# A change to a kernel

A Trainium2 kernel in raw Bass. Each change is traced through the code before it is run; then its result is given, and at the end why.

## The inputs

From the reference program:

~~~python
D_MODEL = 1024
BATCH = 1
SEQ = 1024
DEPTH = 1
CHUNK = 64
QUERY_BLOCK = 128
FOX_HEAD_DIM = 64
N_FOX_HEADS = (D_MODEL // 2) // FOX_HEAD_DIM
D_FOX = N_FOX_HEADS * FOX_HEAD_DIM
GDN_HEAD_DIM = 128
N_GDN_HEADS = (D_MODEL // 2) // GDN_HEAD_DIM
D_GDN = N_GDN_HEADS * GDN_HEAD_DIM
D_MIX = D_FOX + D_GDN
CONV_K = 4
D_FF = 4 * D_MODEL
EPS = 1e-6
PROJ_SIZES = (D_FOX, D_FOX, D_FOX, N_FOX_HEADS, D_GDN, D_GDN, D_GDN, N_GDN_HEADS, N_GDN_HEADS, D_GDN)
D_PROJ = sum(PROJ_SIZES)
kernel_name = "fox_gdn_hymba_sandwich_block"
_drawn_inputs = setup_inputs
def setup_inputs(seed: int = 0) -> dict:
    key = jax.random.key(seed)
    ks = jax.random.split(key, 16)
    f32 = jnp.float32
    def gain(k, n):
        return 1.0 + 0.1 * jax.random.normal(k, (n,), f32)
    x = jax.random.normal(ks[0], (BATCH, SEQ, D_MODEL), f32)
    pre_mix_norm = gain(ks[1], D_MODEL)
    w_in = jax.random.normal(ks[2], (D_MODEL, D_PROJ), f32) * D_MODEL ** -0.5
    fox_f_bias = 3.0 + 0.5 * jax.random.normal(ks[3], (N_FOX_HEADS,), f32)
    fox_out_norm = gain(ks[4], FOX_HEAD_DIM)
    gdn_conv_w = jax.random.normal(ks[5], (CONV_K, 3 * D_GDN), f32) * CONV_K ** -0.5
    gdn_a_log = jnp.log(jax.random.uniform(ks[6], (N_GDN_HEADS,), f32, 1.0, 16.0))
    dt = jnp.exp(jax.random.uniform(ks[7], (N_GDN_HEADS,), f32, np.log(1e-3), np.log(1e-1)))
    gdn_dt_bias = dt + jnp.log(-jnp.expm1(-dt))
    gdn_out_norm = gain(ks[8], GDN_HEAD_DIM)
    w_out = jax.random.normal(ks[9], (D_MIX, D_MODEL), f32) * D_MIX ** -0.5
    post_mix_norm = gain(ks[10], D_MODEL)
    pre_mlp_norm = gain(ks[11], D_MODEL)
    w_up = jax.random.normal(ks[12], (D_MODEL, D_FF), f32) * D_MODEL ** -0.5
    w_down = jax.random.normal(ks[13], (D_FF, D_MODEL), f32) * D_FF ** -0.5
    post_mlp_norm = gain(ks[14], D_MODEL)
    return {"x": x, "pre_mix_norm": pre_mix_norm, "w_in": w_in, "fox_f_bias": fox_f_bias,
            "fox_out_norm": fox_out_norm, "gdn_conv_w": gdn_conv_w, "gdn_a_log": gdn_a_log,
            "gdn_dt_bias": gdn_dt_bias, "gdn_out_norm": gdn_out_norm, "w_out": w_out,
            "post_mix_norm": post_mix_norm, "pre_mlp_norm": pre_mlp_norm, "w_up": w_up,
            "w_down": w_down, "post_mlp_norm": post_mlp_norm}
def setup_inputs(seed=0):
    import zlib
    import numpy as np
    out = dict(_drawn_inputs(seed))
    spreads = {}
    factors = {}
    for name, (base, spread) in spreads.items():
        noise = np.random.default_rng([zlib.crc32(name.encode()), seed]).standard_normal(out[name].shape)
        drawn = base * np.exp(spread * noise) if base else spread * noise
        out[name] = __import__('jax').numpy.asarray(drawn.astype(out[name].dtype))
    for name, factor in factors.items():
        out[name] = (out[name] * factor).astype(out[name].dtype)
    return out
~~~

## The kernel

This version passes the check below. Parts that the changes do not touch are left out, as marked.

~~~python
from contextlib import ExitStack
import concourse.bass as bass
from concourse import mybir
F32 = mybir.dt.float32
F32R = mybir.dt.float32r
BF16 = mybir.dt.bfloat16
ALU = mybir.AluOpType
ACT = mybir.ActivationFunctionType
AX_X = mybir.AxisListType.X
P = 128
SEQ = 1024
D = 1024
KT = D // P
NT = SEQ // P
# ... lines 15 to 17 left out
CHUNK = 128
NCHUNK = SEQ // CHUNK
FOX_HEADS, FOX_DIM = 8, 64
GDN_HEADS, GDN_DIM = 4, 128
D_GDN = GDN_HEADS * GDN_DIM
D_FOX = FOX_HEADS * FOX_DIM
TAPS = 4
EPS = 1e-6
LEVELS = 7
LOWEST = -3.0e38
# ... lines 28 to 39 left out
PAIR_KINDS = [("FV", 0), ("GZ", 0), ("GQ", 0), ("FQ", 0), ("GK", 0), ("FK", 0), ("GV", 0),
              ("FV", 2), ("GQ", 2), ("GZ", 2), ("GK", 2), ("FQ", 2), ("GV", 2), ("FK", 2)]
NPAIR = len(PAIR_KINDS)
CONV_KIND = {"GQ": 0, "GK": 1, "GV": 2}
def pair_is_conv(f):
    return PAIR_KINDS[f][0] in CONV_KIND
CONV_PAIRS = [f for f in range(NPAIR) if pair_is_conv(f)]
# ... lines 47 to 52 stand in the diff
    return {name: n + 1 for n, name in enumerate(names)}
HEAD_PREP = [
# ... lines 55 to 69 left out
FOX_TILES = [(h, hh, qb) for h in range(GDN_HEADS) for hh in range(2) for qb in range(NT)]
NFT = len(FOX_TILES)
FOX_CHUNKS = [(i, c) for i, (_, _, qb) in enumerate(FOX_TILES) for c in range(qb // 4 + 1)]
FOX_CHUNK = {c: n for n, c in enumerate(FOX_CHUNKS)}
NFC = len(FOX_CHUNKS)
def last_chunk(i):
    return FOX_CHUNK[(i, FOX_TILES[i][2] // 4)]
PHASE, LAST_PHASE, FOX_START = 90.0, 34.0, 8.0
PLAN = {"pe": [], "act": [], "dve": [], "pool": [], "sp": []}
def at(engine, time, *item):
    PLAN[engine].append((time, item))
# ... lines 81 to 85 left out
        h, what, g, lev = name
        at("pe", t, "fill", name)
        if what in ("k", "q"):
# ... lines 89 to 100 left out
        if what in ("knT", "kbT", "qnT"):
# ... lines 102 to 109 left out
        if what in ("v", "z", "k", "q", "fv") and g == 1 and h + 1 < GDN_HEADS:
# ... lines 111 to 113 left out
def plan_scan(h):
    length = PHASE if h + 1 < GDN_HEADS else LAST_PHASE
    for c in range(NCHUNK):
        t = (h + 1) * PHASE + (c + 0.3) * length / NCHUNK
        last = h == GDN_HEADS - 1
# ... lines 119 to 126 left out
        if last:
# ... lines 128 to 130 left out
            at("pool", t + 1.0, "z", h)
        if c % 4 == 3:
# ... lines 133 to 139 stand in the diff
    total, share = sum(fox_weight(i) for i in range(NFT)), 0.87
    starts, done = [], 0.0
    for i in range(NFT + 2):
# ... lines 143 to 145 left out
        done += fox_weight(i) if i < NFT else 2.5
    at("act", FOX_START - 4.0, "k_hi", 0)
    at("dve", FOX_START - 2.6, "k_lo", 0)
    for i in range(NFT):
        b, nxt, end = starts[i], starts[i + 1], starts[i + 2]
        nk = FOX_TILES[i][2] + 1
        n, qb = divmod(i, NT)
        at("pool", b - 3.0, "queries", i)
# ... lines 154 to 160 stand in the diff
        at("dve" if FOX_CHUNK[(i, 0)] % 2 else "act", t + 0.55, "copy", i, 0)
        u = max(nxt + 0.6 * length, t + 1.7)
        if qb >= 4:
# ... lines 164 to 166 left out
        v = max(nxt + 0.92 * length, u + 1.7)
        if qb >= 4:
# ... lines 169 to 187 stand in the diff
plan_fox()
ORDER = {engine: [item for _, item in sorted(items, key=lambda x: x[0])] for engine, items in PLAN.items()}
def numbered_of(engine, *kinds):
    return numbered([item for item in ORDER[engine] if item[0] in kinds])
FILLS = [item[1] for item in ORDER["pe"] if item[0] == "fill"]
FILL = numbered(FILLS)
# ... lines 194 to 204 stand in the diff
    return (6, 7, 5, 4, 3) if f < IN_PRE else (1, 6, 7, 5, 2, 4, 3)
IN_SPLIT_ORDER, IN_UP_ORDER = list(IN_BEFORE), list(IN_BEFORE)
# ... lines 207 to 209 left out
IN_UP, IN_SPLIT = numbered(IN_UP_ORDER), numbered(IN_SPLIT_ORDER)
# ... lines 211 to 218 left out
def in_splits_after(f, i):
    if f + 1 == NPAIR:
        return ()
    count, target = IN_SPLIT[(0, 3)], 0
    for g in range(f + 1):
        for j in in_turns(g):
            count = max(count, target)
            target = IN_SPLIT[(g + 1, j)] if (g + 1, j) not in IN_BEFORE else 0
            if (g, j) == (f, i):
                return IN_SPLIT_ORDER[count:max(count, target)]
# ... lines 229 to 237 left out
def wide(ap, n):
    return ap.unsqueeze(2).to_broadcast([ap.shape[0], ap.shape[1], n])
def stacked(ap, n):
    return ap.unsqueeze(1).to_broadcast([ap.shape[0], n, ap.shape[1]])
def build(nc, x, pre_mix_norm, w_in, fox_f_bias, fox_out_norm, gdn_conv_w, gdn_a_log,
# ... lines 243 to 249 left out
    with ExitStack() as ctx:
        def sem(name):
            return ctx.enter_context(nc.semaphore(name))
        ps = ctx.enter_context(nc.psum_tensor("ps", [P, 8 * 512], F32))
        def banks(first, count=1):
# ... lines 255 to 261 stand in the diff
        ident = const[:, IDENT, :]
        gates_all = placed("gates_all", 143616, [P, 4, GDN_HEADS, NT])
        conv_all = placed("conv_all", 144128, [P, TAPS * 3 * GDN_HEADS])
        fox_norm_row = placed("fox_norm_row", 144320, [P, FOX_DIM])
        gdn_norm_row = placed("gdn_norm_row", 144576, [P, GDN_DIM])
# ... lines 267 to 269 left out
        minus_half = placed("minus_half", 146112, [P, 16])
# ... lines 271 to 316 left out
        SET_AT = (45184, 69760)
# ... lines 318 to 322 left out
        z_tok = [placed(f"z_tok{s}", at + 20480, [P, NT, P]) for s, at in enumerate(SET_AT)]
        mixed_half = [placed(f"mixed_half{s}", at, [P, HT, D]) for s, at in enumerate((94336, 147424))]
        k_split = [placed(f"k_split{s}", 110720 + 4096 * s, [P, SEQ], F32R) for s in range(2)]
        cum_row = [placed(f"cum_row{s}", at, [P, SEQ]) for s, at in enumerate((123008, 118912))]
        probs = [placed(f"probs{s}", 127104 + 4096 * s, [P, SEQ]) for s in range(2)]
# ... lines 328 to 332 left out
        sq_fox = placed("sq_fox", 142464, [P, FOX_DIM])
        sq_gdn = placed("sq_gdn", 142720, [P, P])
        SMALL = 143232
        g_last = [placed(f"g_last{s}", SMALL + 32 * s, [P, NCHUNK]) for s in range(2)]
# ... lines 337 to 348 stand in the diff
        c_raw = {"z": placed("c_raw_z", 163808, [P, SEQ]), "v": placed("c_raw_v", 167904, [P, SEQ]),
                 "k": placed("c_raw_k", 180192, [P, SEQ]), "q": placed("c_raw_q", 184288, [P, SEQ])}
# ... lines 351 to 369 left out
        scan_ps, fox_s, fox_t, fox_o = banks(0), banks(4, 2), banks(6), banks(7)
# ... lines 371 to 380 left out
        def conv_tap(f, s, tap):
            kind, h = PAIR_KINDS[f]
            col = (tap * 3 + CONV_KIND[kind]) * GDN_HEADS + h + s
            return conv_all[:, col:col + 1]
        def mixed_fox(half, h):
            return mixed_half[half][:, :, h * P:(h + 1) * P]
        def mixed_gdn(half, h):
            return mixed_half[half][:, :, D_FOX + h * P:D_FOX + (h + 1) * P]
# ... lines 389 to 421 left out
        masks_ready = sem("masks_ready")
# ... lines 423 to 441 left out
        row_loaded = [sem(f"row_loaded{s}") for s in range(2)]
        filled = sem("filled")
# ... lines 444 to 450 stand in the diff
        state_ready = sem("state_ready")
        o_read = sem("o_read")
        k_hi_ready = sem("k_hi_ready")
        k_lo_ready = sem("k_lo_ready")
        q_hi_ready = sem("q_hi_ready")
# ... lines 456 to 474 stand in the diff
        w_out_lo = sem("w_out_lo")
# ... lines 476 to 482 left out
        I_BT = numbered([(5, 0), (3, 0), (5, 1), (3, 1), (6, 0), (7, 0), (6, 1), (7, 1), (4, 2)])
        BT_PARTS = (slice(0, 3 * P), slice(3 * P, 4 * P), slice(0, 4 * P))
# ... lines 485 to 495 left out
        POST = numbered(POST_ORDER)
# ... lines 497 to 582 left out
        m_turned = sem("m_turned")
# ... lines 584 to 635 left out
        UP, SPLIT = numbered(UP_ORDER), numbered(SPLIT_ORDER)
# ... lines 637 to 692 left out
        NSTEP = len(PASSES) * FP
# ... lines 694 to 722 left out
        def _(sp):
# ... lines 724 to 802 left out
            def load_g_row(h):
                if h >= 1:
                    sp.wait_ge(dve_prep, max(DVE_PREP[("read", (h - 1, what, 1, 0))] for what in "NA"))
                sp.dma_start(decay[:, :, :].rearrange("p t d -> p (t d)"),
                             gate_dram[FOX_HEADS + h:FOX_HEADS + h + 1, :].to_broadcast([P, SEQ])).then_inc(g_row_loaded, 16)
            def load_kk(n):
                h, hh = divmod(n, 2)
# ... lines 810 to 812 left out
                for half in range(2):
                    sp.dma_start(kk_raw[half * FOX_DIM:(half + 1) * FOX_DIM, :], proj_dram[h, KIND_ROW["FK"], hh * FOX_DIM:(hh + 1) * FOX_DIM, :]).then_inc(kk_loaded, 16)
            def load_q2(n):
                h, hh = divmod(n, 2)
# ... lines 817 to 819 left out
                for half in range(2):
                    sp.dma_start(q2[n % 2][half * FOX_DIM:(half + 1) * FOX_DIM, :], proj_dram[h, KIND_ROW["FQ"], hh * FOX_DIM:(hh + 1) * FOX_DIM, :]).then_inc(q2_loaded[n % 2], 16)
            def load_cum(n):
                if n >= 2:
                    sp.wait_ge(fox_max, NT * (n - 1))
# ... lines 825 to 828 left out
                sp.dma_start(cum_row[n % 2][:, :], gate_dram[n:n + 1, :].to_broadcast([P, SEQ])).then_inc(row_loaded[n % 2], 16)
            def load_fox(n):
                load_kk(n)
                load_q2(n)
                load_cum(n)
# ... lines 834 to 840 stand in the diff
            sp.wait_ge(i_lo_ready, len(IN_SPLIT_ORDER))
            sp.wait_ge(i_s_ready, 4 * NPAIR)
# ... lines 843 to 859 left out
            for item in ORDER["sp"]:
                what, n = item[1:]
                if what == "fox":
# ... lines 863 to 986 left out
        def _(act):
# ... lines 988 to 1059 left out
            def post(f, s):
                kind, _ = PAIR_KINDS[f]
# ... lines 1062 to 1106 left out
            for n in range(2):
                act.wait_ge(gate_done, n + 1)
                nc.scalar.activation(gate_y[:, n * HALF:(n + 1) * HALF], gate_ps[:, n * HALF:(n + 1) * HALF], ACT.Identity,
                                     bias=row_bias[:, :]).then_inc(gate_read, 1)
# ... lines 1111 to 1130 left out
            for f in range(NPAIR):
                for n, i in enumerate(in_turns(f)):
# ... lines 1133 to 1140 left out
                    if f == 1 and n == 2:
                        act.wait_ge(gate_dve, 4)
                        nc.scalar.activation(gate_rows[ROW_BETA:ROW_BETA + GDN_HEADS, :], gate_y[ROW_BETA:ROW_BETA + GDN_HEADS, :], ACT.Exp,
                                             scale=-1.0).then_inc(gate_act, 1)
# ... lines 1145 to 1157 left out
            def k_hi(n):
# ... lines 1159 to 1164 left out
                nc.scalar.activation(k_split[n % 2][:, :], kk_raw[:, :], ACT.Copy).then_inc(k_hi_ready, 1)
            def g_last_out(p):
                act.wait_ge(g_row_loaded, 16 * (p + 1))
                if p >= 2:
                    act.wait_ge(state_ready, (p - 1) * (NCHUNK + 1))
                last = decay[:, :, :].rearrange("p t d -> p (t d)")[:, CHUNK - 1::CHUNK]
                nc.scalar.activation(g_last[p % 2][:, :], last, ACT.Exp).then_inc(act_prep, 1)
            def decay_out(p):
                act.wait_ge(pool_prep, POOL_PREP[("decay", p)])
                for t in range(NT):
                    done = nc.scalar.activation(decay[:, t, :], decay[:, t, :], ACT.Exp, bias=gates_all[:, MINUS_G, p, t:t + 1])
                done.then_inc(act_prep, 1)
            def square(name):
                p, what, g, _ = name
# ... lines 1179 to 1182 left out
                nc.scalar.activation((kn if what == "k" else qn)[:, :, :], bank4(FILL[name] - 1), ACT.Square).then_inc(act_prep, 1)
            def read(name):
                p, what, g, _ = name
                s, four = p % 2, slice(4 * g, 4 * g + 4)
                dst = {"fv": v_tok[s][:, four, :], "z": z_tok[s][:, four, :], "knT": knT[:, :, :], "qnT": qnT[:, :, :], "kbT": kbT[:, :, :],
# ... lines 1188 to 1194 stand in the diff
            def p_chunk(i, c):
                n = FOX_CHUNK[(i, c)]
                nb = min(4, FOX_TILES[i][2] + 1 - 4 * c)
                act.wait_ge(fox_turned, n + 1)
                if n >= 2:
                    act.wait_ge(fox_pv, n - 1)
# ... lines 1201 to 1221 stand in the diff
                nc.scalar.activation(mixed_gdn(c // HT, h)[:, c % HT, :], scan_ps[:, 2 * P:3 * P], ACT.Copy).then_inc(o_read, 1)
# ... lines 1223 to 1228 stand in the diff
                                     accum_out=gdn_ss[:, c:c + 1]).then_inc(gdn_square_done, 1)
            def w_hi_part(c):
# ... lines 1231 to 1234 left out
                nc.scalar.activation(big_hi[:, :, c * P:(c + 1) * P], w_out_raw[c % 7][:, :, :], ACT.Copy).then_inc(w_out_hi, 1)
            for item in ORDER["act"]:
                kind, n = item[:2]
# ... lines 1238 to 1244 left out
                    decay_out(n)
                elif kind == "exp":
# ... lines 1247 to 1254 stand in the diff
                    gdn_square(n, item[2])
                elif kind == "k_hi":
# ... lines 1257 to 1260 left out
            def m_hi_part(t):
# ... lines 1262 to 1264 left out
                nc.scalar.activation(m_hi[t % 2][:, :, :], mixed_banks(t).rearrange("p (k m) -> p k m", k=KT), ACT.Copy).then_inc(m_hi_ready, 1)
            def out_square(t):
# ... lines 1267 to 1269 left out
                nc.scalar.activation(y_buf[t % 2][:, :], out_banks(t), ACT.Square, accum_out=o_ss[:, t:t + 1]).then_inc(o_square, 1)
            def x_new_square(t):
                act.wait_ge(x_new_ready, t + 1)
                nc.scalar.activation(y_buf[t % 2][:, :], x_t[t % 2][:, :], ACT.Square, accum_out=o_ss[:, NT + t:NT + t + 1]).then_inc(o_square, 1)
            def h2_out(t):
                act.wait_ge(h2_turned, t + 1)
                if t < HT:
                    cols = slice(t * P, (t + 1) * P)
                    turned = banks(6, 2).rearrange("p (k m) -> p k m", k=KT)
                    nc.scalar.activation(ba_hi[:, :, cols], turned, ACT.Copy).then_inc(h2_hi_ready, 1)
                    nc.scalar.activation(h_raw[:, :, cols], turned, ACT.Copy).then_inc(h2_raw_ready, 1)
                else:
                    cols = slice((t - HT) * P, (t - HT + 1) * P)
                    nc.scalar.activation(h_b22[:, :, cols], banks(7).rearrange("p (k m) -> p k m", k=HK), ACT.Copy).then_inc(h2_raw_ready, 1)
# ... lines 1284 to 1460 left out
        def _(dve):
# ... lines 1462 to 1484 left out
            for t in range(NT):
# ... lines 1486 to 1494 left out
                nc.vector.scalar_tensor_tensor(out=x_n[t % 2][:, :], in0=x_in[t % 6][:, :], scalar=x_rs[:, t:t + 1], in1=pre_row[:, :],
                                               op0=ALU.mult, op1=ALU.mult).then_inc(x_normed, 1)
# ... lines 1497 to 1515 left out
            i_lo(0, 7)
# ... lines 1517 to 1522 stand in the diff
            i_lo(0, 3)
            log_rows = slice(ROW_CUM, ROW_BETA + GDN_HEADS)
            g_rows = slice(ROW_G, ROW_G + GDN_HEADS)
            r_rows = slice(ROW_REST, ROW_REST + GDN_HEADS)
            def gates(n):
# ... lines 1528 to 1532 left out
                elif n == 1:
                    nc.vector.scalar_tensor_tensor(out=gate_y[g_rows, :], in0=gate_y[g_rows, :], scalar=0.0, in1=gate_u[g_rows, :],
                                                   op0=ALU.max, op1=ALU.add).then_inc(gate_dve, 1)
                elif n == 2:
                    dve.wait_ge(gate_dve, 2)
                    nc.vector.tensor_scalar(gate_y[g_rows, :], gate_y[g_rows, :], row_a[g_rows, 1:2], -1.0, ALU.mult, ALU.mult).then_inc(gate_dve, 1)
                elif n == 3:
                    dve.wait_ge(gate_dve, 3)
                    dve.wait_ge(keep_loaded, 16)
                    nc.vector.tensor_tensor_scan(gate_rows[:, :], keep[:, :], gate_y[:, :], 0.0, ALU.mult, ALU.add).then_inc(gate_dve, 1)
                else:
                    dve.wait_ge(gate_dve, 4)
                    by_chunk = gate_rows[g_rows, :].rearrange("p (n c) -> p n c", c=CHUNK)
                    nc.vector.tensor_tensor(gate_rows[r_rows, :].rearrange("p (n c) -> p n c", c=CHUNK),
                                            by_chunk[:, :, CHUNK - 1:CHUNK].to_broadcast([GDN_HEADS, NCHUNK, CHUNK]), by_chunk,
                                            ALU.subtract).then_inc(gate_dve, 1)
            def gates_out(half):
                dve.wait_ge(gate_turned, 2 + half)
# ... lines 1551 to 1608 left out
            def norm_mean(name):
                p, what, g, _ = name
# ... lines 1611 to 1615 left out
            def norm_scale(name):
                p, what, g, _ = name
# ... lines 1618 to 1621 left out
            def k_beta(name):
                p, _, g, _ = name
# ... lines 1624 to 1627 left out
            def read(name):
# ... lines 1629 to 1632 left out
                if what == "v":
                    nc.vector.tensor_tensor(vb[:, g, :, :], src, wide(gates_all[:, BETA, p, four], P), ALU.mult).then_inc(dve_prep, 1)
                elif what in ("N", "A"):
                    dve.wait_ge(act_prep, ACT_PREP[("decay", p)])
                    dst = n_low[:, g, :, :] if what == "N" else a_t[s][:, four, :]
                    nc.vector.tensor_tensor(dst, src, decay[:, four, :], ALU.mult).then_inc(dve_prep, 1)
# ... lines 1639 to 1648 left out
            def p_chunk(i, c):
                n = FOX_CHUNK[(i, c)]
                nb = min(4, FOX_TILES[i][2] + 1 - 4 * c)
                dve.wait_ge(fox_turned, n + 1)
                if n >= 2:
                    dve.wait_ge(fox_pv, n - 1)
                nc.vector.tensor_copy(probs_t[1][:, 0:nb, :], fox_t[:, 0:nb * P].rearrange("p (t d) -> p t d", t=nb)).then_inc(pt_dve, 1)
            def fox_scores(i):
                nk, n = (FOX_TILES[i][2] + 1) * P, i // NT
                dve.wait_ge(fox_scored, i + 1)
                dve.wait_ge(row_loaded[n % 2], 16 * (n // 2 + 1))
# ... lines 1660 to 1679 stand in the diff
            def scan_state(h, c):
                dve.wait_ge(scan_done, h * NCHUNK + c + 1)
                dve.wait_ge(state_ready, h * (NCHUNK + 1) + c + 1)
                nc.vector.scalar_tensor_tensor(out=state[:, :], in0=state[:, :], scalar=g_last[h % 2][:, c:c + 1],
                                               in1=scan_ps[:, P:2 * P], op0=ALU.mult, op1=ALU.add).then_inc(state_ready, 1)
            def state_zero(h):
                if h >= 1:
# ... lines 1687 to 1720 stand in the diff
                    norm_mean(n)
                elif kind == "scale":
# ... lines 1723 to 1727 left out
                elif kind == "max":
# ... lines 1729 to 1738 stand in the diff
                    state_zero(n)
                elif kind == "v_new":
                    scan_v_new(n, item[2])
                elif kind == "state":
# ... lines 1743 to 1750 stand in the diff
                nc.vector.tensor_tensor(m_lo[t % 2][:, :, :], mixed_banks(t).rearrange("p (k m) -> p k m", k=KT), m_hi[t % 2][:, :, :].bitcast(F32),
                                        ALU.subtract).then_inc(m_lo_ready, 1)
            def h2_lo_part(t):
                dve.wait_ge(h2_raw_ready, t + 1)
                cols = slice(t * P, (t + 1) * P)
                nc.vector.tensor_tensor(ba_lo[:, :, cols], banks(6, 2).rearrange("p (k m) -> p k m", k=KT), ba_hi[:, :, cols].bitcast(F32),
                                        ALU.subtract).then_inc(h2_lo_ready, 1)
            def t1_part(t):
                cols = slice((t - HT) * P, (t - HT + 1) * P)
# ... lines 1760 to 1762 left out
            def t3_part(t):
                cols = slice((t - HT) * P, (t - HT + 1) * P)
# ... lines 1765 to 1767 left out
            def out_mean(t, second):
                col = NT * second + t
                dve.wait_ge(o_square, 2 * t + 1 + second)
                nc.vector.tensor_scalar(o_ms[:, col:col + 1], o_ss[:, col:col + 1], 1.0 / D, EPS, ALU.mult, ALU.add).then_inc(o_mean, 1)
            def out_norm(t):
# ... lines 1773 to 1775 left out
                nc.vector.scalar_tensor_tensor(out=y_buf[t % 2][:, :], in0=out_banks(t), scalar=o_rs[:, t:t + 1], in1=post_mix_row[:, :],
                                               op0=ALU.mult, op1=ALU.mult).then_inc(y_done, 1)
# ... lines 1778 to 1930 left out
        def _(pool):
# ... lines 1932 to 1995 left out
            def k_decayed(name):
                p, _, g, _ = name
# ... lines 1998 to 2002 left out
            def k_beta_grown(name):
                p, _, g, _ = name
                pool.wait_ge(filled, FILL[name])
                nc.gpsimd.tensor_tensor(kbg[:, g, :, :], kbg[:, g, :, :], wide(gates_all[:, G_EXP, p, 4 * g:4 * g + 4], P), ALU.mult).then_inc(pool_prep, 1)
            def q_grown(name):
                p, _, g, _ = name
                pool.wait_ge(filled, FILL[name])
                nc.gpsimd.tensor_tensor(qn[:, :, :], qn[:, :, :], wide(gates_all[:, G_EXP, p, 4 * g:4 * g + 4], P), ALU.mult).then_inc(pool_prep, 1)
# ... lines 2011 to 2022 left out
            def queries(i):
                n, qb = i // NT, i % NT
                if n >= 0 and qb == 0:
# ... lines 2026 to 2028 left out
                src = q2[n % 2][:, qb * P:(qb + 1) * P]
                nc.gpsimd.tensor_tensor(q_hi[i % 2][:, :], src, zeros[:, 0:1].to_broadcast([P, P]), ALU.add).then_inc(q_hi_ready, 1)
# ... lines 2031 to 2041 stand in the diff
                nc.gpsimd.tensor_tensor(big_lo[:, :, c * P:(c + 1) * P], w_out_raw[c % 7][:, :, :], big_hi[:, :, c * P:(c + 1) * P].bitcast(F32),
                                        ALU.subtract).then_inc(w_out_lo, 1)
# ... lines 2044 to 2049 stand in the diff
                if kind == "power":
                    norm_power(n)
# ... lines 2052 to 2067 left out
                elif kind == "tail_power":
# ... lines 2069 to 2074 left out
            def power(n):
                col = (n // 2 + NT * (n % 2)) if n < 2 * NT else n
# ... lines 2077 to 2158 left out
        def _(pe):
            def turn_x(t):
# ... lines 2161 to 2163 left out
                for k in range(KT):
                    last = nc.tensor.transpose(x_banks(t)[:, k * P:(k + 1) * P], x_n[t % 2][:, k * P:(k + 1) * P], ident)
# ... lines 2166 to 2328 left out
            def scores(i):
                n, qb = i // NT, i % NT
# ... lines 2331 to 2337 left out
                nk = (qb + 1) * P
# ... lines 2339 to 2346 left out
            def turn(i, c):
# ... lines 2348 to 2352 left out
                for kb in range(4 * c, min(4 * c + 4, FOX_TILES[i][2] + 1)):
                    last = nc.tensor.transpose(fox_t[:, (kb - 4 * c) * P:(kb - 4 * c + 1) * P], probs[i % 2][:, kb * P:(kb + 1) * P], ident)
                last.then_inc(fox_turned, 1)
            def times_v(i, c):
# ... lines 2357 to 2363 left out
                for kb in range(4 * c, min(4 * c + 4, qb + 1)):
                    last = nc.tensor.matmul(fox_o[:, 0:FOX_DIM], probs_t[n % 2][:, kb - 4 * c, :], v_tok[h % 2][:, kb, hh * FOX_DIM:(hh + 1) * FOX_DIM],
                                            start=(kb == 0), stop=(kb == qb))
                last.then_inc(fox_pv, 1)
            def scan_first(h, c):
                s, n = h % 2, h * NCHUNK + c
                pe.wait_ge(state_ready, h * (NCHUNK + 1) + c + 1)
                if n >= 1:
                    pe.wait_ge(o_read, n)
# ... lines 2373 to 2376 left out
            def scan_second(h, c):
                s = h % 2
                pe.wait_ge(v_new_ready, h * NCHUNK + c + 1)
# ... lines 2380 to 2382 left out
            for item in ORDER["pe"]:
                kind, n = item[:2]
# ... lines 2385 to 2388 left out
                elif kind == "turn":
                    turn(n, item[2])
                elif kind == "pv":
                    times_v(n, item[2])
                elif kind == "scan_v":
                    scan_first(n, item[2])
                else:
# ... lines 2396 to 2402 stand in the diff
                    last = nc.tensor.transpose(mixed_banks(t)[:, k * P:(k + 1) * P], mixed_tile(t)[:, k * P:(k + 1) * P], ident)
                last.then_inc(m_turned, 1)
            def turn_h2(t):
# ... lines 2406 to 2408 left out
                for k in range(KT):
                    last = nc.tensor.transpose(banks(6, 2)[:, k * P:(k + 1) * P], y_buf[t % 2][:, k * P:(k + 1) * P], ident)
                last.then_inc(h2_turned, 1)
            turn_mixed(0)
            for t in range(NT):
# ... lines 2414 to 2418 left out
                for n in range(2):
                    acc = banks(2 * (t % 2) + n)
                    cols = slice(n * HALF, (n + 1) * HALF)
                    for k in range(KT):
                        nc.tensor.matmul(acc, m_hi[t % 2][:, k, :], big_hi[:, k, cols], start=(k == 0), stop=False)
                        nc.tensor.matmul(acc, m_hi[t % 2][:, k, :], big_lo[:, k, cols], start=False, stop=False)
                        last = nc.tensor.matmul(acc, m_lo[t % 2][:, k, :], big_hi[:, k, cols], start=False, stop=(k == KT - 1))
                last.then_inc(out_done, 1)
                if t >= 1:
                    turn_h2(t - 1)
            def up(f, i):
# ... lines 2430 to 2468 left out
                for k in range(HK):
                    nc.tensor.matmul(acc, ring_hi[r][:, k, :], b_hi[:, k, :], start=(first and k == 0), stop=False, skip_group_check=True)
                    nc.tensor.matmul(acc, ring_hi[r][:, k, :], b_lo[:, k, :], start=False, stop=False, skip_group_check=True)
                    last = nc.tensor.matmul(acc, ring_lo[r][:, k, :], b_hi[:, k, :], start=False, stop=(k == HK - 1), skip_group_check=True)
# ... lines 2473 to 2499 left out
            for n in range(NSTEP - LAST):
                p, kf = divmod(n, FP)
                pe.wait_ge(d_lo_ready, 2 * n + 2)
                for m in range(HT):
                    if kf == 0:
                        banks_ready(p, m)
                    last = d_product(n, m, kf == 0 and p in (0, 3), kf == FP - 1)
# ... lines 2507 to 2509 left out
            for m in range(HT):
                for n in range(NSTEP - LAST, NSTEP):
                    if m == 0:
                        pe.wait_ge(d_lo_ready, 2 * n + 2)
                    last = d_product(n, m, False, n == NSTEP - 1)
# ... lines 2515 to 2518 left out
def shape_constants():
    import numpy as np
    row, col = np.arange(P)[:, None], np.arange(P)[None, :]
# ... lines 2522 to 2553 left out
~~~

## The check

Each version is built for the chip and then run in the instruction-level simulator with its race detector on. The run must end, and the outputs must be finite and agree with the reference within bounds. A version can fail by a data race, a semaphore race, a deadlock, NaN or inf, wrong values, a read of memory that it has not written, or a refusal by the build. The simulator fills memory that was never written with NaN and refuses most reads of bytes that still belong to an earlier tile.

## Change 1, to the kernel above

~~~diff
--- before.py
+++ after.py
@@ -47,6 +47,7 @@
 PAIR_OF = {(kind, h + side): f for f, (kind, h) in enumerate(PAIR_KINDS) for side in range(2)}
 ROW_CUM, ROW_BETA, ROW_G, ROW_REST = 0, 32, 64, 96
 BETA, MINUS_G, G_EXP, G_REST = range(4)
+HT = NT // 2
 IDENT, DECAY_MASK, LEVEL_MASK = 0, 1, 2
 N_CONST = 2 + LEVELS
 def numbered(names):
@@ -133,7 +134,8 @@
             tail = ("gdn", h, c // 4)
             at("dve", t + 4.0, "tail_mean", tail)
             at("pool", t + 4.1, "tail_power", tail)
-            at("dve", t + (6.0 if last else 8.0), "tail_norm", tail, c // 4)
+            for k in range(4):
+                at("dve", t + (6.0 + 0.4 * k if last else 8.0 + 2.0 * k), "tail_norm", "gdn", (h, c - 3 + k))
 def fox_weight(i):
     return 1.6 + 0.27 * FOX_TILES[i][2]
 def plan_fox():
@@ -154,7 +156,6 @@
         at("pe", b, "scores", i)
         at("dve", b + 0.6 + 0.07 * nk, "max", i)
         at("act", b + 1.6 + 0.2 * nk, "exp", i)
-        at("dve", b + 2.4 + 0.3 * nk, "inverse", i)
         length = end - nxt
         t = max(nxt + 0.22 * length, b + 2.7 + 0.3 * nk)
         at("pe", t, "turn", i, 0)
@@ -169,19 +170,18 @@
             at("pe", v, "pv", i, 1)
         else:
             v = u
-        at("dve", v + 0.7, "out", i)
-        at("act", v + 1.2, "fox_square", i)
+        at("act", v + 0.7, "out", i)
         if qb == 4 and n + 1 < 2 * GDN_HEADS:
             at("act", b + 0.5, "k_hi", n + 1)
             at("dve", b + 1.8, "k_lo", n + 1)
         if qb == 2 and 1 <= n < 2 * GDN_HEADS - 1:
             at("sp", b, "load", "fox", n + 1)
-        if qb == NT - 1 and n % 2 == 1:
-            tail = ("fox", n // 2)
+        if qb % HT == HT - 1:
+            tail = ("fox", n, qb // HT)
             at("dve", v + 1.9, "tail_mean", tail)
             at("pool", v + 2.0, "tail_power", tail)
-            for half in range(2):
-                at("dve", v + (4.0 if n == 2 * GDN_HEADS - 1 else 8.0 + 4.0 * half), "tail_norm", tail, half)
+            for k in range(HT):
+                at("dve", v + (3.6 + 0.3 * k if i == NFT - 1 else 5.0 + 1.5 * k), "tail_norm", "fox", (n, qb - HT + 1 + k))
 for _p in range(GDN_HEADS):
     plan_prep(_p)
     plan_scan(_p)
@@ -194,11 +194,15 @@
 ACT_PREP = numbered_of("act", "square", "read", "gl", "decay")
 DVE_PREP = numbered_of("dve", "mean", "scale", "kb", "read")
 POOL_PREP = numbered_of("pool", "power", "decay", "kd", "kbg", "qd", "level", "R0")
+TAILS = [item[1] for item in ORDER["pool"] if item[0] == "tail_power"]
+TAIL = numbered(TAILS)
+MEAN = numbered([item[1] for item in ORDER["dve"] if item[0] == "tail_mean"])
 NORM_SUM = numbered_of("dve", "mean")
-TAILS = [item[1] for item in ORDER["dve"] if item[0] == "tail_mean"]
-TAIL = numbered(TAILS)
+FOX_RR = numbered([tail for tail in MEAN if tail[0] == "fox"])
 NORMS = [item[1:] for item in ORDER["dve"] if item[0] == "tail_norm"]
 NORM = numbered(NORMS)
+def norms_of(t):
+    return max(count for (_, (_, tile)), count in NORM.items() if tile == t)
 IN_PRE = 2
 IN_BEFORE = [(0, 1), (1, 1), (0, 2), (1, 2)]
 def in_turns(f):
@@ -255,7 +259,6 @@
             return ps[:, first * 512:(first + count) * 512]
         def placed(name, at, shape, dt=F32):
             return nc.alloc_sbuf_tensor_at(name, shape, dt, offset=at)
-        HT = NT // 2
         HK = KT // 2
         FP = FT // 2
         const = placed("const", 16512, [P, N_CONST - 1, P])
@@ -337,12 +340,11 @@
         sums = placed("sums", 147392, [P, 2, 4])
         means = placed("means", 146880, [P, 2, 4])
         powers = placed("powers", 146912, [P, 2, 4])
-        row_max = placed("row_max", SMALL + 64, [P, 2])
-        neg_max = placed("neg_max", SMALL + 96, [P, 2])
-        row_sum = placed("row_sum", SMALL + 128, [P, 4])
-        row_inv = placed("row_inv", SMALL + 160, [P, 4])
-        fox_ss = [placed(f"fox_ss{s}", SMALL + 192 + 64 * s, [P, 16]) for s in range(2)]
-        fox_ms = placed("fox_ms", SMALL + 320, [P, 16])
+        row_min = placed("row_min", SMALL + 64, [P, 2])
+        row_sum = placed("row_sum", SMALL + 128, [P, 2, NT])
+        fox_ss = placed("fox_ss", SMALL + 192, [P, 2, NT])
+        fox_rr = placed("fox_rr", SMALL + 256, [P, 2, NT])
+        fox_ms = placed("fox_ms", SMALL + 320, [P, 2, NT])
         gdn_ss = placed("gdn_ss", 146208, [P, NT])
         gdn_ms = placed("gdn_ms", 146240, [P, NT])
         wait_holder = placed("wait_holder", 146272, [P, 1])
@@ -444,7 +446,6 @@
         act_prep = sem("act_prep")
         dve_prep = sem("dve_prep")
         pool_prep = sem("pool_prep")
-        norm_sum = sem("norm_sum")
         scan_v = sem("scan_v")
         scan_done = sem("scan_done")
         v_new_ready = sem("v_new_ready")
@@ -456,19 +457,17 @@
         q_ready = sem("q_ready")
         fox_scored = sem("fox_scored")
         fox_max = sem("fox_max")
-        fox_neg_max = sem("fox_neg_max")
         fox_exp = sem("fox_exp")
         fox_turned = sem("fox_turned")
         pt_act = sem("pt_act")
         pt_dve = sem("pt_dve")
         fox_pv = sem("fox_pv")
-        fox_inv = sem("fox_inv")
         fox_read = sem("fox_read")
-        fox_square_done = sem("fox_square_done")
         gdn_square_done = sem("gdn_square_done")
+        rr_ready = sem("rr_ready")
+        norm_sum = sem("norm_sum")
         tail_mean = sem("tail_mean")
         tail_power = sem("tail_power")
-        tail_scaled = sem("tail_scaled")
         z_normed = sem("z_normed")
         mixed_ready = sem("mixed_ready")
         w_out_hi = sem("w_out_hi")
@@ -834,7 +833,7 @@
             def load_w_out(c):
                 if c >= 1:
                     sp.wait_ge(scan_done, (GDN_HEADS - 1) * NCHUNK)
-                    sp.wait_ge(mixed_ready, NORM[(("gdn", GDN_HEADS - 2, 1), 1)])
+                    sp.wait_ge(mixed_ready, NORM[("gdn", (GDN_HEADS - 2, NT - 1))])
                 if c >= 7:
                     sp.wait_ge(w_out_lo, c - 6)
                 sp.dma_start(w_out_raw[c % 7][:, :, :], w_out_k[:, :, c * P:(c + 1) * P]).then_inc(group_loaded[NT + c], 16)
@@ -1188,7 +1187,7 @@
                        "qdT": qdT[s][:, four, :], "X": xb[:, g, :, :], "W": w_all[s][:, four, :]}[what]
                 act.wait_ge(filled, FILL[name])
                 if what == "z" and g == 0 and p >= 2:
-                    act.wait_ge(mixed_ready, NORM[(("gdn", p - 2, 1), 1)])
+                    act.wait_ge(mixed_ready, NORM[("gdn", (p - 2, NT - 1))])
                 if what == "fv" and g == 0 and p >= 2:
                     act.wait_ge(fox_pv, last_chunk(16 * (p - 1) - 1) + 1)
                 nc.scalar.activation(dst, bank4(FILL[name] - 1), ACT.Copy).then_inc(act_prep, 1)
@@ -1201,21 +1200,19 @@
                 nc.scalar.activation(probs_t[0][:, 0:nb, :], fox_t[:, 0:nb * P].rearrange("p (t d) -> p t d", t=nb), ACT.Copy).then_inc(pt_act, 1)
             def fox_exps(i):
                 nk = (FOX_TILES[i][2] + 1) * P
-                act.wait_ge(fox_neg_max, i + 1)
-                if i >= 4:
-                    act.wait_ge(fox_inv, i - 3)
-                nc.scalar.activation(probs[i % 2][:, 0:nk], probs[i % 2][:, 0:nk], ACT.Exp, bias=neg_max[:, i % 2:i % 2 + 1],
-                                     accum_out=row_sum[:, i % 4:i % 4 + 1]).then_inc(fox_exp, 1)
-            def fox_square(i):
+                n, qb = divmod(i, NT)
+                act.wait_ge(fox_max, i + 1)
+                if n >= 2 and qb % HT == 0:
+                    act.wait_ge(tail_mean, MEAN[("fox", n - 2, qb // HT)])
+                nc.scalar.activation(probs[i % 2][:, 0:nk], probs[i % 2][:, 0:nk], ACT.Exp, bias=row_min[:, i % 2:i % 2 + 1], scale=-1.0,
+                                     accum_out=row_sum[:, n % 2, qb:qb + 1]).then_inc(fox_exp, 1)
+            def fox_out(i):
                 h, hh, qb = FOX_TILES[i]
+                act.wait_ge(fox_pv, last_chunk(i) + 1)
+                nc.scalar.activation(mixed_fox(qb // HT, h)[:, qb % HT, hh * FOX_DIM:(hh + 1) * FOX_DIM], fox_o[:, 0:FOX_DIM], ACT.Copy)
                 if i >= 1:
-                    act.wait_ge(fox_square_done, i)
-                if i >= 32 and i % 16 == 0:
-                    act.wait_ge(tail_mean, TAIL[("fox", h - 2)])
-                act.wait_ge(fox_read, i + 1)
-                col = 2 * qb + hh
-                nc.scalar.activation(sq_fox[:, :], mixed_fox(qb // HT, h)[:, qb % HT, hh * FOX_DIM:(hh + 1) * FOX_DIM], ACT.Square,
-                                     accum_out=fox_ss[h % 2][:, col:col + 1]).then_inc(fox_square_done, 1)
+                    act.wait_ge(fox_read, i)
+                nc.scalar.activation(sq_fox[:, :], fox_o[:, 0:FOX_DIM], ACT.Square, accum_out=fox_ss[:, hh, qb:qb + 1]).then_inc(fox_read, 1)
             def o_out(h, c):
                 n = h * NCHUNK + c
                 act.wait_ge(state_ready, h * (NCHUNK + 1) + c + 2)
@@ -1223,6 +1220,8 @@
             def gdn_square(h, c):
                 n = h * NCHUNK + c
                 act.wait_ge(o_read, n + 1)
+                if h >= 1 and c % HT == 0:
+                    act.wait_ge(tail_mean, MEAN[("gdn", h - 1, c // HT)])
                 if n >= 1:
                     act.wait_ge(gdn_square_done, n)
                 nc.scalar.activation(sq_gdn[:, :], mixed_gdn(c // HT, h)[:, c % HT, :], ACT.Square,
@@ -1247,8 +1246,8 @@
                     fox_exps(n)
                 elif kind == "copy":
                     p_chunk(n, item[2])
-                elif kind == "fox_square":
-                    fox_square(n)
+                elif kind == "out":
+                    fox_out(n)
                 elif kind == "o":
                     o_out(n, item[2])
                 elif kind == "o_square":
@@ -1517,6 +1516,8 @@
             dve.wait_ge(params_loaded, 16 * PARAM_LOADS)
             nc.vector.tensor_copy(ident_bf[:, :], ident).then_inc(masks_ready, 1)
             nc.vector.tensor_copy(causal_bf[:, :], causal[:, :]).then_inc(masks_ready, 1)
+            nc.vector.tensor_scalar(fox_norm_row[:, :], fox_norm_row[:, :], FOX_DIM ** 0.5, None, ALU.mult).then_inc(masks_ready, 1)
+            nc.vector.tensor_scalar(gdn_norm_row[:, :], gdn_norm_row[:, :], GDN_DIM ** 0.5, None, ALU.mult).then_inc(masks_ready, 1)
             i_lo(0, 5)
             bt_lo_part(4, 2)
             i_lo(0, 4)
@@ -1660,20 +1661,9 @@
                 if i >= 2:
                     dve.wait_ge(fox_turned, last_chunk(i - 2) + 1)
                 nc.vector.memset(wait_holder[:, :], 0.0)
-                nc.vector.tensor_tensor_reduce(out=probs[i % 2][:, 0:nk], in0=fox_s[:, 0:nk], in1=cum_row[n % 2][:, 0:nk], scale=1.0,
-                                               scalar=LOWEST, op0=ALU.add, op1=ALU.max,
-                                               accum_out=row_max[:, i % 2:i % 2 + 1]).then_inc(fox_max, 1)
-                dve.wait_ge(fox_max, i + 1)
-                nc.vector.tensor_scalar(neg_max[:, i % 2:i % 2 + 1], row_max[:, i % 2:i % 2 + 1], -1.0, None, ALU.mult).then_inc(fox_neg_max, 1)
-            def fox_inverse(i):
-                dve.wait_ge(fox_exp, i + 1)
-                nc.vector.reciprocal(row_inv[:, i % 4:i % 4 + 1], row_sum[:, i % 4:i % 4 + 1]).then_inc(fox_inv, 1)
-            def fox_out(i):
-                h, hh, qb = FOX_TILES[i]
-                dve.wait_ge(fox_inv, i + 1)
-                dve.wait_ge(fox_pv, last_chunk(i) + 1)
-                nc.vector.tensor_scalar(mixed_fox(qb // HT, h)[:, qb % HT, hh * FOX_DIM:(hh + 1) * FOX_DIM], fox_o[:, 0:FOX_DIM],
-                                        row_inv[:, i % 4:i % 4 + 1], None, ALU.mult).then_inc(fox_read, 1)
+                nc.vector.tensor_tensor_reduce(out=probs[i % 2][:, 0:nk], in0=fox_s[:, 0:nk], in1=cum_row[n % 2][:, 0:nk], scale=-1.0,
+                                               scalar=-LOWEST, op0=ALU.add, op1=ALU.min,
+                                               accum_out=row_min[:, i % 2:i % 2 + 1]).then_inc(fox_max, 1)
             def scan_v_new(h, c):
                 dve.wait_ge(scan_v, h * NCHUNK + c + 1)
                 nc.vector.tensor_tensor(v_new[:, :], u_all[h % 2][:, c, :], scan_ps[:, 0:P], ALU.subtract).then_inc(v_new_ready, 1)
@@ -1687,34 +1677,30 @@
                     dve.wait_ge(state_ready, h * (NCHUNK + 1))
                 nc.vector.memset(state[:, :], 0.0).then_inc(state_ready, 1)
             def mean(tail):
-                if tail[0] == "fox":
-                    h = tail[1]
-                    dve.wait_ge(fox_square_done, 16 * (h + 1))
-                    if h >= 1:
-                        dve.wait_ge(tail_scaled, NORM[(("fox", h - 1), 1)])
-                    nc.vector.tensor_scalar(fox_ms[:, :], fox_ss[h % 2][:, :], 1.0 / FOX_DIM, EPS, ALU.mult, ALU.add).then_inc(tail_mean, 1)
-                else:
-                    h, half = tail[1:]
-                    cols = slice(half * HT, (half + 1) * HT)
-                    dve.wait_ge(gdn_square_done, h * NCHUNK + (half + 1) * HT)
-                    nc.vector.tensor_scalar(gdn_ms[:, cols], gdn_ss[:, cols], 1.0 / GDN_DIM, EPS, ALU.mult, ALU.add).then_inc(tail_mean, 1)
-            def norm(tail, half):
-                dve.wait_ge(tail_power, TAIL[tail])
-                if tail[0] == "fox":
-                    h = tail[1]
-                    o = mixed_fox(half, h).rearrange("p t (a d) -> p t a d", a=2)
-                    rs = fox_ms[:, half * NT:(half + 1) * NT].rearrange("p (t a) -> p t a", a=2)
-                    nc.vector.tensor_tensor(o, o, rs.unsqueeze(3).to_broadcast([P, HT, 2, FOX_DIM]), ALU.mult).then_inc(tail_scaled, 1)
-                    weight = fox_norm_row[:, :].unsqueeze(1).unsqueeze(1).to_broadcast([P, HT, 2, FOX_DIM])
-                    dve.wait_ge(tail_scaled, NORM[(tail, half)])
-                    nc.vector.tensor_tensor(o, o, weight, ALU.mult).then_inc(mixed_ready, 1)
-                else:
-                    h = tail[1]
-                    o = mixed_gdn(half, h)
-                    nc.vector.tensor_tensor(o, o, wide(gdn_ms[:, half * HT:(half + 1) * HT], P), ALU.mult).then_inc(tail_scaled, 1)
-                    dve.wait_ge(tail_scaled, NORM[(tail, half)])
-                    dve.wait_ge(z_normed, h + 1)
-                    nc.vector.tensor_tensor(o, o, z_tok[h % 2][:, half * HT:(half + 1) * HT, :], ALU.mult).then_inc(mixed_ready, 1)
+                what, n, half = tail
+                cols = slice(half * HT, (half + 1) * HT)
+                if what == "gdn":
+                    dve.wait_ge(gdn_square_done, n * NCHUNK + (half + 1) * HT)
+                    nc.vector.tensor_scalar(gdn_ms[:, cols], gdn_ss[:, cols], GDN_DIM * EPS, None, ALU.add).then_inc(tail_mean, 1)
+                    return
+                r, rr = row_sum[:, n % 2, cols], fox_rr[:, n % 2, cols]
+                dve.wait_ge(fox_read, n * NT + (half + 1) * HT)
+                nc.vector.scalar_tensor_tensor(out=rr, in0=r, scalar=FOX_DIM * EPS, in1=r, op0=ALU.mult, op1=ALU.mult).then_inc(rr_ready, 1)
+                dve.wait_ge(rr_ready, FOX_RR[tail])
+                nc.vector.tensor_tensor(fox_ms[:, n % 2, cols], fox_ss[:, n % 2, cols], rr, ALU.add).then_inc(tail_mean, 1)
+            def fox_norm(n, qb):
+                h, hh = divmod(n, 2)
+                dve.wait_ge(tail_power, TAIL[("fox", n, qb // HT)])
+                dve.wait_ge(masks_ready, 4)
+                o = mixed_fox(qb // HT, h)[:, qb % HT, hh * FOX_DIM:(hh + 1) * FOX_DIM]
+                nc.vector.scalar_tensor_tensor(out=o, in0=o, scalar=fox_ms[:, n % 2, qb:qb + 1], in1=fox_norm_row[:, :],
+                                               op0=ALU.mult, op1=ALU.mult).then_inc(mixed_ready, 1)
+            def gdn_norm(h, c):
+                dve.wait_ge(tail_power, TAIL[("gdn", h, c // HT)])
+                dve.wait_ge(z_normed, h + 1)
+                o = mixed_gdn(c // HT, h)[:, c % HT, :]
+                nc.vector.scalar_tensor_tensor(out=o, in0=o, scalar=gdn_ms[:, c:c + 1], in1=z_tok[h % 2][:, c, :],
+                                               op0=ALU.mult, op1=ALU.mult).then_inc(mixed_ready, 1)
             for item in ORDER["dve"]:
                 kind, n = item[:2]
                 if kind == "mean":
@@ -1729,10 +1715,6 @@
                     fox_scores(n)
                 elif kind == "copy":
                     p_chunk(n, item[2])
-                elif kind == "inverse":
-                    fox_inverse(n)
-                elif kind == "out":
-                    fox_out(n)
                 elif kind == "k_lo":
                     k_lo(n)
                 elif kind == "zero":
@@ -1743,8 +1725,10 @@
                     scan_state(n, item[2])
                 elif kind == "tail_mean":
                     mean(n)
-                else:
-                    norm(n, item[2])
+                elif n == "fox":
+                    fox_norm(*item[2])
+                else:
+                    gdn_norm(*item[2])
             heads_over(dve)
             def m_lo_part(t):
                 dve.wait_ge(m_hi_ready, t + 1)
@@ -2031,11 +2015,12 @@
                 pool.wait_ge(q_hi_ready, i + 1)
                 nc.gpsimd.tensor_tensor(q_lo[i % 2][:, :], src, q_hi[i % 2][:, :].bitcast(F32), ALU.subtract).then_inc(q_ready, 1)
             def power(tail):
-                pool.wait_ge(tail_mean, TAIL[tail])
-                if tail[0] == "fox":
-                    nc.gpsimd.tensor_tensor(fox_ms[:, :], fox_ms[:, :], minus_half[:, 0:16], ALU.pow).then_inc(tail_power, 1)
-                else:
-                    cols = slice(tail[2] * HT, (tail[2] + 1) * HT)
+                what, n, half = tail
+                cols = slice(half * HT, (half + 1) * HT)
+                pool.wait_ge(tail_mean, MEAN[tail])
+                if what == "fox":
+                    nc.gpsimd.tensor_tensor(fox_ms[:, n % 2, cols], fox_ms[:, n % 2, cols], minus_half[:, 0:HT], ALU.pow).then_inc(tail_power, 1)
+                else:
                     nc.gpsimd.tensor_tensor(gdn_ms[:, cols], gdn_ms[:, cols], minus_half[:, 0:HT], ALU.pow).then_inc(tail_power, 1)
             def w_lo_part(c):
                 pool.wait_ge(w_out_hi, c + 1)
@@ -2044,6 +2029,7 @@
             pool.wait_ge(i_lo_ready, len(IN_SPLIT_ORDER))
             def z_weighted(h):
                 pool.wait_ge(act_prep, ACT_PREP[("read", (h, "z", 1, 0))])
+                pool.wait_ge(masks_ready, 4)
                 nc.gpsimd.tensor_tensor(z_tok[h % 2][:, :, :], z_tok[h % 2][:, :, :], stacked(gdn_norm_row[:, :], NT), ALU.mult).then_inc(z_normed, 1)
             for item in ORDER["pool"]:
                 kind, n = item
@@ -2396,7 +2382,13 @@
                     scan_second(n, item[2])
             pe.wait_ge(w_out_lo, KT)
             def turn_mixed(t):
-                pe.wait_ge(mixed_ready, len(NORMS) - (1 if t < HT else 0))
+                pe.wait_ge(mixed_ready, norms_of(t))
+                if t == 0:
+                    pe.wait_ge(fox_max, NFT)
+                    pe.wait_ge(state_ready, GDN_HEADS * (NCHUNK + 1))
+                    pe.wait_ge(o_read, GDN_HEADS * NCHUNK)
+                elif t == 1:
+                    pe.wait_ge(fox_read, NFT)
                 if t >= 2:
                     pe.wait_ge(m_lo_ready, t)
                 for k in range(KT):
~~~

### Trace

**Step 1. Hunks, in order.**
- `HT` becomes a module constant.
- The gdn tail plan has four `tail_norm` items `("gdn", (h, c-3+k))` in place of one.
- The fox plan drops `inverse` and `fox_square`, moves `out` to ACT at v+0.7, and uses tails `("fox", n, half)` with four norms each.
- `TAIL` follows Pool order. `MEAN`, `FOX_RR` and `norms_of` are new.
- The small buffers are laid out anew: `row_min`, `row_sum`, `fox_ss`, `fox_rr`, `fox_ms`.
- Semaphores `fox_neg_max`, `fox_inv`, `fox_square_done` and `tail_scaled` go; `rr_ready` comes and `norm_sum` moves.
- Waits in `load_w_out` and the `z` read use the new `NORM` keys.
- ACT: `fox_exps`, `fox_out` and `gdn_square` change.
- DVE: two in-place scalings of norm rows, a negated reduce, new `mean`, `fox_norm`, `gdn_norm` and dispatch.
- Pool: `power` and `z_weighted` change.
- PE: the waits of `turn_mixed` change.

**Step 2. Bytes.** `SMALL` = 143232. `g_last` takes +0..64, `row_min` +64..72, `row_sum` 2·8·4 = 64 bytes at +128..192, `fox_ss` +192..256, `fox_rr` +256..320, `fox_ms` +320..384. The end is 143616, exactly where `gates_all` starts. None overlap.

**Step 3. Softmax sign.** The reduce has `scale=-1.0`, `op1=ALU.min`, start `-LOWEST` = 3e38. With the scale applied before the reduction, `probs` holds -(s+cum) and `row_min` holds -max. The ACTIVATE forms func(scale·in + bias), giving exp(s+cum-max). A masked score becomes a large positive number that the minimum ignores and exp sends to 0. The Trainium skill does not say where this builder applies the scale; the old value 1.0 could not show it. The usual form is consistent.

**Step 4. Algebra of the norms.** Let r be the row sum and o the undivided output. The wanted value is (o/r)/sqrt(ss/(64r²)+EPS) = 8·o/sqrt(ss+64·EPS·r²). `mean` forms r·64·EPS·r, then adds `fox_ss`; Pool raises to -1/2; the row carries `FOX_DIM ** 0.5` = 8. For gdn, sqrt(128)·o/sqrt(ss+128·EPS), and the row carries sqrt(128). The z product carries that row once per head. Both agree.

**Step 5. Are the scaled rows ready?** DVE waits `params_loaded`, then increments `masks_ready` four times. `z_weighted` and `fox_norm` wait for 4. The four printed increments are all on DVE; lines that wait for 2 still mean the first two copies. Whether both rows are among the parameter loads is in left-out lines.

**Step 6. `row_min` and `probs` reuse.** The reduce of tile i waits `fox_turned, last_chunk(i - 2) + 1`, and that turn needs exp(i-2), the reader of slot i%2. ACT waits `fox_max, i + 1`, which the reduce itself increments. The old DVE self-wait on `fox_max` is gone, but it protected the negation, also gone. Does `wait_holder`'s repeated memset lose an order? `fox_scored` for tile i+1 comes after PE overwrites `fox_s`, which must follow the reduce of tile i. The line with that PE wait is left out.

**Step 7. `row_sum` and `fox_ss` reuse.** Tile (n=2, qb=0) waits `MEAN[("fox", 0, 0)]` before writing parity 0, columns 0..3; (2,4) waits for half 1; n=7 waits for n=5. `fox_out` of these tiles follows their exp on ACT, so `fox_ss` is covered by the same wait. `tail_mean` is incremented by the add, which follows the rr instruction after a self-wait, so both reads are finished. `mean` waits `fox_read` 4, 8, ..., 64 for n=0..7, matching one increment per tile.

**Step 8. `fox_out` on ACT.** It waits `fox_pv`, copies bank 7 and squares bank 7; only the square increments `fox_read`. ScalarE is strict FIFO, and `decay_out` likewise counts a group by its last instruction. `sq_fox` reuse waits `fox_read, i`. The next PV group already used `fox_read`, whose meaning (bank 7 free) is kept.

**Step 9. Could the moved item deadlock ACT?** `out(i)` needs PV at v. Copy (i+1,·) needs PV of two chunks before, at most a chunk of tile i or earlier. PV of tile i+1 needs out(i), which lies near starts[i+2], while u of tile i+1 is at least starts[i+2]+0.6·length. Prerequisites lie earlier in time than dependents, so no cycle appears here.

**Step 10. Counts.** `FOX_RR` follows the DVE order of fox means and rr increments match. `TAIL` follows Pool order, where `tail_power` is incremented. Norms come at least 1.6 after `tail_power`, so a 0.1 swap between engines is harmless. Norm items are ("tail_norm", "gdn", (h, c)); `item[1:]` gives the keys used, and dispatch reaches `n == "fox"` only after every other kind.

**Step 11. The later last gdn norm.** For h=0, c=7 has t = 90+82.1 = 172.1; the last norm is at t+14 = 186.1, formerly 180.1. ACT's z read for p=2 waits on it. If that read is planned between 180 and 186, DVE items before the norm could need later ACT items. `HEAD_PREP` and the fill times are left out, so this stays open, a real but unshown hazard.

**Step 12. `gdn_ss`, `gdn_ms`, `fox_ms`, `fox_rr`.** `gdn_square` gains a wait for the previous head's mean of the same half. DVE rewrites `gdn_ms` only after many self-waits on `state_ready`. `fox_ms` is rewritten after the `rr_ready` self-wait, and `fox_rr`'s old reader precedes a norm that waited through Pool. `fox_norm` reads ACT's copy after `tail_power`, which implies the mean and so `fox_read`.

**Step 13. `turn_mixed`.** `norms_of(0)` is the greatest count among all fox and gdn norms of tile 0, eight plus four; DVE increments in order. The PSUM readers formerly covered by nearly all norms now have their own waits: `fox_max, NFT` for banks 4-5, `state_ready` 36 and `o_read` 32 for bank 0, `fox_read` 64 for bank 7. The last `fox_read` implies the last PV and hence the copies out of bank 6. Fill banks: DVE and ACT pass their prep reads before the last state and o. The address of `mixed_banks` is left out; the waits fit 4-5 and 6-7. Tiles 1..7 may still be normalised meanwhile, in other columns of `mixed_half`.

**Step 14. SBUF reuse after the looser wait.** Could ACT or SP overwrite `z_tok[1]` while norms of tiles 4..7 are pending? The placements of `m_hi`, `x_t` and the body of `heads_over` are left out; no printed line shows an overlap.

**Step 15. Legality.** The new scalars are [P,1] fp32, both tensor inputs of the norms are in SBUF starting at partition 0, and Pool touches SBUF only. Copy, Square and Exp are already used together in this loop.

**Step 16. Weighing.** No printed line yields a fault. Remaining risks are the 186.1 norm against the unseen z read, and SBUF reuse behind the earlier `turn_mixed`. The riskiest new access is the PE writing banks still read by the head phase, closed by `pe.wait_ge(fox_max, NFT)`, `pe.wait_ge(o_read, GDN_HEADS * NCHUNK)` and `pe.wait_ge(fox_read, NFT)`. The forecast is a pass.

Verdict before the run: it passes the check (chance of passing: 77 in 100).

### Result

The version passed the check. It also gave the right result on a Trainium2 chip.

## Why change 1 passed

A near version failed with a data race:

~~~text
PsumBankConflict: PSUM bank conflict (core 0): Activation READ(ps) and the earlier PE WRITE(ps) both use PSUM bank 7, partitions 0-31, and nothing orders them: the earlier instruction is PE instruction #3277 and engine Activation is only synchronized with PE instructions through #3261.
Prior Instruction I-13412 :  PE Matmult out=[dt.float32@ps_set+3968:[[4096, 128], [1, 128]]] in=[dt.float32@const_49_set:[[1024, 128], [1, 128]], dt.float32@mixed_half0_154_set+1920:[[4096, 128], [1, 128]]] start_tensor_calc=True stop_tensor_calc=True is_transpose=True tile_size=(128, 128) tile_position=(0, 0)  update:S[m_turned]++1
[cut]
~~~

From that version to this one:

~~~diff
--- before.py
+++ after.py
@@ -2384,4 +2384,10 @@
             def turn_mixed(t):
                 pe.wait_ge(mixed_ready, norms_of(t))
+                if t == 0:
+                    pe.wait_ge(fox_max, NFT)
+                    pe.wait_ge(state_ready, GDN_HEADS * (NCHUNK + 1))
+                    pe.wait_ge(o_read, GDN_HEADS * NCHUNK)
+                elif t == 1:
+                    pe.wait_ge(fox_read, NFT)
                 if t >= 2:
                     pe.wait_ge(m_lo_ready, t)
~~~

The easiest place to break is the looser `pe.wait_ge(mixed_ready, norms_of(t))`. For t = 0 and t = 1 it waits only up to the last norm of those tiles, which is in half 0. The last fox tile, i = 63, has qb = 7 and lies in half 1; its norm comes later and is not waited for. `turn_mixed(1)` could then write bank 7 while ACT still had `fox_o` to read.

`pe.wait_ge(fox_read, NFT)` under `elif t == 1` closes this. `fox_read` reaches 64 only when the square of the last tile has read bank 7.

The near version lacks these waits, and its message shows the result. The PE transpose writes `ps_set+3968`, which is 384 elements into bank 7 (start 3584), from `mixed_half0` offset 1920 = 1024 + 896: t = 1, k = 7. PE #3277 is 16 past #3261, the two sets of eight transposes. The ACT reader is likely `fox_out`; the message does not name that instruction. Before the change, `len(NORMS) - (1 if t < HT else 0)` covered these readers.

The rule that two engines on one bank and quadrant must be ordered comes from the message and the Trainium skill's PSUM page. The waits at t == 0 name readers of other banks; leaving them out alone is not run.

The trace in hindsight. The forecast was right. Step 13 decided it, and step 16 named the lines. Its counts hold: 8 + 4 norms for tile 0, `state_ready` 36, `o_read` 32, `fox_read` 64. The message places t = 1 in banks 6 and 7, as step 13 guessed with the address left out. The pass settles, for the checker, the open doubts of step 11 (the norm at 186.1 against the z read) and step 14 (SBUF reuse), and the sign order of step 3; the chip run gave the right values too. Steps 5, 6, 11, 13 and 14 rested partly on left-out lines, and step 3 on a guess about `scale`.

To carry over. When a wait for nearly all work is narrowed to one tile's work, list every reader of the PSUM banks written next that the old count covered by implication, and find a wait for each.
